# A change to a kernel

A Trainium2 kernel in Tile. Each change is traced through the code before it is run; then its result is given, and at the end why.

## The inputs

From the reference program:

~~~python
D_MODEL = 1024
BATCH = 1
SEQ = 512
DEPTH = 1
DEC_BATCH = 8
DEC_SEQ = 4
PAST_LEN = 4096
PAGE_SIZE = 128
LRU_WIDTH = D_MODEL // 2
LRU_HEADS = 8
LRU_HEAD_DIM = LRU_WIDTH // LRU_HEADS
LRU_CONV = 4
LRU_C = 8.0
SC_WIDTH = D_MODEL // 2
SC_CONV = 3
SSM_WIDTH = D_MODEL // 2
SSM_GROUP = 16
SSM_GROUPS = SSM_WIDTH // SSM_GROUP
SSM_STATE = 64
N_BRANCH = 3
D_FF = 4 * D_MODEL
N_IN = 2 * LRU_WIDTH + 3 * SC_WIDTH + SSM_WIDTH + N_BRANCH * D_MODEL
SPLITS = [LRU_WIDTH, 2 * LRU_WIDTH, 2 * LRU_WIDTH + SC_WIDTH, 2 * LRU_WIDTH + 2 * SC_WIDTH,
          2 * LRU_WIDTH + 3 * SC_WIDTH, 2 * LRU_WIDTH + 3 * SC_WIDTH + SSM_WIDTH]
ALPHA = (2 * DEPTH) ** 0.25
BETA = (8 * DEPTH) ** -0.25
LN_EPS = 1e-5
kernel_name = "hybrid_rglru_shortconv_s5_step"
F32 = jnp.float32
_first_inputs = setup_inputs
_narrow_inputs = setup_inputs
~~~

The reference program's inputs, by name, type and shape:

~~~text
x_prompt: float32 [1, 512, 1024]
x_sample: float32 [8, 4, 1024]
state_lru_conv: float32 [1, 8, 3, 512]
state_lru_h: float32 [1, 8, 512]
state_sconv: float32 [1, 8, 2, 512]
state_ssm_re: float32 [1, 8, 32, 64]
state_ssm_im: float32 [1, 8, 32, 64]
w_in: float32 [1, 1024, 6144]
conv_a_w: float32 [1, 4, 512]
conv_a_b: float32 [1, 512]
gate_x_w: float32 [1, 8, 64, 64]
gate_x_b: float32 [1, 512]
gate_a_w: float32 [1, 8, 64, 64]
gate_a_b: float32 [1, 512]
lru_lambda: float32 [1, 512]
conv_b_w: float32 [1, 3, 512]
ssm_a_re: float32 [1, 32, 64]
ssm_a_im: float32 [1, 32, 64]
ssm_log_dt: float32 [1, 32, 64]
ssm_b_re: float32 [1, 32, 64, 16]
ssm_b_im: float32 [1, 32, 64, 16]
ssm_c_re: float32 [1, 32, 16, 64]
ssm_c_im: float32 [1, 32, 16, 64]
ssm_d: float32 [1, 512]
glu_w: float32 [1, 512, 512]
glu_b: float32 [1, 512]
proj_a: float32 [1, 512, 1024]
proj_b: float32 [1, 512, 1024]
proj_c: float32 [1, 512, 1024]
w_out: float32 [1, 1024, 1024]
ln1_g: float32 [1, 1024]
ln1_b: float32 [1, 1024]
mlp_up: float32 [1, 1024, 4096]
mlp_down: float32 [1, 4096, 1024]
ln2_g: float32 [1, 1024]
ln2_b: float32 [1, 1024]
~~~

## The kernel

This version passes the check below. Parts that the changes do not touch are left out, as marked.

~~~python
import math
from contextlib import ExitStack
import numpy as np
import concourse.bass as bass
import concourse.tile as tile
from concourse import mybir
from concourse._compat import with_exitstack
from concourse.masks import make_identity
F32 = mybir.dt.float32
F32R = mybir.dt.float32r
I32 = mybir.dt.int32
AF = mybir.ActivationFunctionType
ALU = mybir.AluOpType
MUL, ADD, SUB = ALU.mult, ALU.add, ALU.subtract
D = 1024
NB, NS = 8, 4
TS = NB * NS
TP = 512
T = TS + TP
H2 = T // 2
HA = TS + TP // 2
HB = TP // 2
KT = D // 128
NCH = T // 4
ALPHA = 2.0 ** 0.25
EPS = 1e-5
MAGIC = 12582912.0
DFF = 4096
NG = DFF // 512
RAHEAD = 2
W2 = 1
AH1 = 4
CP = {}
# ... lines 34 to 39 left out
NCP = _o
ST = {"lc": 0, "lh": 108, "sc": 144, "sr": 216, "si": 360}
NST = 504
def z_blocks():
    us = [20, 21, 22, 23]
    xy = [b for c in range(4) for b in (c, 4 + c)]
    sb = [8, 9, 10, 11]
    cs = [b for c in range(4) for b in (12 + c, 16 + c)]
    return us, xy, sb, cs
@with_exitstack
def kernel_body(ctx: ExitStack, tc: tile.TileContext, I, O):
    nc = tc.nc
    V, S, G, PE = nc.vector, nc.scalar, nc.gpsimd, nc.tensor
    const = ctx.enter_context(tc.tile_pool(name="const", bufs=1))
    slot = ctx.enter_context(tc.tile_pool(name="slot", bufs=14))
    rawp = ctx.enter_context(tc.tile_pool(name="rawp", bufs=3))
    wp = ctx.enter_context(tc.tile_pool(name="wp", bufs=4))
    tp_ = ctx.enter_context(tc.tile_pool(name="tmp", bufs=4))
    small = ctx.enter_context(tc.tile_pool(name="small", bufs=6))
    psb = ctx.enter_context(tc.tile_pool(name="psb", bufs=4, space=bass.MemoryType.PSUM))
    ph1 = ExitStack()
    s1 = ph1.enter_context(tc.tile_pool(name="s1", bufs=1))
    s2 = ph1.enter_context(tc.tile_pool(name="s2", bufs=2))
    def stile(dt=F32, shape=(128, 4, T), name="s"):
        return slot.tile(list(shape), dt, tag="s", name=name)
    def ttile(n=T, name="t"):
        return tp_.tile([128, n], F32, tag="t", name=name)
    def big():
        return psb.tile([128, 2, 512], F32, tag="big", name="big")
    def flat(ps):
        return ps[:, :, 0:H2]
    def two(ap):
        return ap.rearrange("p (h n) -> p h n", h=2)
    NSUB = I["w"].shape[0]
    wst = {"raw": 0, "sub": 0, "r": {}, "hl": {}, "wp2": None, "cnt": -1, "ahead": 2}
    def w_load(i):
        r = rawp.tile([128, 1024], F32, tag="raw", name="raw")
        nc.sync.dma_start(out=r, in_=I["w"][i])
        wst["r"][i] = r
    def w_raw(i):
        while wst["raw"] <= min(i + RAHEAD, NSUB - 1):
            w_load(wst["raw"])
            wst["raw"] += 1
    def w_split(i):
        w_raw(i)
        r = wst["r"].pop(i)
        pool = wp
        if wst["wp2"] is not None:
            wst["cnt"] += 1
            if wst["cnt"] % (4 + W2) >= 4:
                pool = wst["wp2"]
        h = pool.tile([128, 1024], F32R, tag="wh", name="wh")
        l = pool.tile([128, 1024], F32R, tag="wl", name="wl")
        S.copy(h, r)
        V.tensor_tensor(l, r, h.bitcast(F32), op=SUB)
        wst["hl"][i] = (h, l)
    def wget(i, ahead=None):
        ahead = wst["ahead"] if ahead is None else ahead
        while wst["sub"] <= min(i + ahead, NSUB - 1):
            w_split(wst["sub"])
            wst["sub"] += 1
        return wst["hl"].pop(i)
    cur = [0]
    def wnext(ahead=None):
        r = wget(cur[0], ahead)
        cur[0] += 1
        return r
    def mm3(pairs, first, last, wh, wl, xh, xl):
        for oi, (w, x) in enumerate(((wh, xh), (wh, xl), (wl, xh))):
            for out, a, b in pairs:
                PE.matmul(out, w, x[:, a:b], start=first and oi == 0, stop=last and oi == 2)
    HALVES = ((0, H2), (H2, T))
    PHALVES = ((0, HA), (HA, T))
    def outs_flat(ps):
        return [(ps[:, h, 0:H2], h * H2, (h + 1) * H2) for h in range(2)]
    def outs_p(ps):
        return [(ps[:, 0, 0:HA], 0, HA), (ps[:, 1, TS:HA], HA, T)]
    warm = const.tile([128, 1], F32, name="warm")
    V.memset(warm, 0.0)
    S.activation(warm, warm, AF.Tanh)
    xr = [stile(name="xraw") for _ in range(2)]
    xh = [stile(F32R, name="xh") for _ in range(2)]
    xl = [stile(F32R, name="xl") for _ in range(2)]
    cp = const.tile([128, NCP], F32, name="cp")
    gw = const.tile([128, 2, 4, 128], F32, name="gw")
    def C(n, a=0, b=None):
        o, w = CP[n]
        return cp[:, o + a:o + (w if b is None else b)]
    st = const.tile([128, NST], F32, name="st")
    st_lc = st[:, 0:108].rearrange("p (c b k) -> p c b k", c=4, b=9)
# ... lines 130 to 133 left out
    UW = 384
    wu = {}
    for q in range(4):
        r = rawp.tile([128, 1024], F32, tag="raw", name="raw")
        if q == 0:
            for e in range(2):
                nc.sync.dma_start(out=xr[0][:, e], in_=I["xT"][:, e])
                nc.sync.dma_start(out=r[:, e * UW:(e + 1) * UW], in_=I["w"][q, :, e * UW:(e + 1) * UW])
        else:
            nc.sync.dma_start(out=xr[q // 2][:, 2 * (q % 2):2 * (q % 2) + 2], in_=I["xT"][:, 2 * q:2 * q + 2])
            nc.sync.dma_start(out=r[:, 0:2 * UW], in_=I["w"][q, :, 0:2 * UW])
        h = wp.tile([128, 1024], F32R, tag="wh", name="wh")
        l = wp.tile([128, 1024], F32R, tag="wl", name="wl")
        for e in range(2):
            k = 2 * q + e
            xv, xhv, xlv = (t[k // 4][:, k % 4] for t in (xr, xh, xl))
            ws = slice(e * UW, (e + 1) * UW)
            S.copy(xhv, xv)
            V.tensor_copy(h[:, ws], r[:, ws])
            V.tensor_tensor(l[:, ws], r[:, ws], h[:, ws].bitcast(F32), op=SUB)
            V.tensor_tensor(xlv, xv, xhv.bitcast(F32), op=SUB)
        wu[q] = (h, l)
    wst["raw"] = wst["sub"] = cur[0] = 4
    nc.sync.dma_start(out=cp, in_=I["cp"])
    nc.sync.dma_start(out=gw, in_=I["gw"])
    ident = const.tile([128, 128], F32, name="ident")
    make_identity(nc, ident)
    def X(k):
        return xh[k // 4][:, k % 4], xl[k // 4][:, k % 4]
    U = stile(shape=(128, 16, NCH), name="U")
    us_t = stile(shape=(128, 4, 4, NCH), name="us_t")
    def us_evac(ct, ps):
        for h in range(2):
            src = ps[:, h, 0:H2].rearrange("p (n s) -> p s n", s=4)
            dst = us_t[:, ct, :, h * (NCH // 2):(h + 1) * (NCH // 2)]
            (S.copy if h else V.tensor_copy)(dst, src)
    ups = [big() for _ in range(3)]
    for q in range(4):
        h, l = wu[q]
        for k2 in range(2):
            k = 2 * q + k2
            a, b = X(k)
            for ct in range(3):
                sl = slice(k2 * UW + ct * 128, k2 * UW + ct * 128 + 128)
                mm3(outs_flat(ups[ct]), k == 0, k == KT - 1, h[:, sl], l[:, sl], a, b)
    for ct in range(3):
        us_evac(ct, ups[ct])
    def tt(e, o, a, b, op):
        e.tensor_tensor(o, a, b, op=op)
    def ts(e, o, a, s0, s1_, op0, op1=None):
        if op1 is None:
            e.tensor_scalar(o, a, s0, None, op0=op0)
        else:
            e.tensor_scalar(o, a, s0, s1_, op0=op0, op1=op1)
    def ptile(n, name, dt=F32):
        return const.tile([128, n], dt, name=name)
    scr = {"o": 0}
    def stemp(n):
        o = scr["o"]
        scr["o"] += n
        return scr["t"][:, o:o + n]
    def precise_exp(dst, v, n, name):
        k = stemp(n)
        r = stemp(n)
        ii = ptile(n, name + "i", I32)
        ts(V, r, v, -87.0, 88.0, ALU.max, ALU.min)
        ts(V, k, r, 1.4426950408889634, MAGIC, MUL, ADD)
        ts(V, k, k, MAGIC, None, SUB)
        V.scalar_tensor_tensor(r, k, -0.693359375, r, op0=MUL, op1=ADD)
        V.scalar_tensor_tensor(r, k, 2.12194440e-4, r, op0=MUL, op1=ADD)
        cs = [1.0 / math.factorial(i) for i in range(8)]
        ts(V, dst, r, cs[7], cs[6], MUL, ADD)
        for c in cs[5::-1]:
            tt(V, dst, dst, r, MUL)
            ts(V, dst, dst, c, None, ADD)
        ts(V, ii, k, 127.0, 8388608.0, ADD, MUL)
        tt(V, dst, dst, ii.bitcast(F32), MUL)
    P = {}
    def params():
        scr["t"] = stile(shape=(128, 2176), name="scr")
        ev = stemp(20)
        ex = stemp(20)
        V.tensor_copy(ev[:, 0:16], C("ldt"))
        V.scalar_tensor_tensor(ev[:, 16:20], C("lam"), -1.0, C("lam"), op0=MUL, op1=ALU.min)
        precise_exp(ex, ev, 20, "e0")
        step, e = ex[:, 0:16], ex[:, 16:20]
# ... lines 220 to 232 left out
        V.scalar_tensor_tensor(sp, sp, 2.0, sq, op0=MUL, op1=ADD)
# ... lines 234 to 251 left out
        ts(V, kk, angf, 2.0 / math.pi, MAGIC, MUL, ADD)
        ts(V, kk, kk, MAGIC, None, SUB)
        c1 = float(np.float32(int(math.pi / 2 * 2048) / 2048.0))
        c2_ = math.pi / 2 - c1
# ... lines 256 to 261 left out
        sn = const.tile([128, 8, 16], F32, name="sn")
        cn = const.tile([128, 8, 16], F32, name="cn")
# ... lines 264 to 292 left out
        A_r = const.tile([128, 16, 4], F32, name="A_r")
        A_i = const.tile([128, 16, 4], F32, name="A_i")
        F_r = const.tile([128, 16, 4], F32, name="F_r")
        F_i = const.tile([128, 16, 4], F32, name="F_i")
        u1, u2 = stemp(16), stemp(16)
        def cmul(orr, oi, ar, ai, br, bi):
            tt(V, u1, ar, br, MUL)
            tt(V, u2, ai, bi, MUL)
            tt(V, orr, u1, u2, SUB)
            tt(V, u1, ar, bi, MUL)
            tt(V, u2, ai, br, MUL)
            tt(V, oi, u1, u2, ADD)
# ... lines 305 to 351 left out
    Y = stile(shape=(128, 16, NCH), name="Y")
    zc = stile(shape=(128, 4, 4, NCH), name="zc")
    SU = {}
    ssr = const.tile([128, 16, NB], F32, name="ssr")
    ssi = const.tile([128, 16, NB], F32, name="ssi")
    def ssm_pre(u):
        j0 = 2 * u
        bc = s1.tile([128, 2, 4, 32], F32, tag="bc", name="bc", bufs=2)
        nc.sync.dma_start(out=bc, in_=I["bc"][:, j0:j0 + 2])
        wt = s1.tile([128, 2, 2, 4, 32], F32, tag="wt", name="wt")
        oo = s2.tile([128, 2, 2, 4, 32], F32, tag="oo", name="oo")
        t1 = s1.tile([128, 2, 4, 32], F32, tag="xc", name="sp1")
        t2 = s1.tile([128, 2, 4, 32], F32, tag="xd", name="sp2")
        nci = s2.tile([128, 2, 32], F32, tag="nci", name="nci")
        sh = [128, 2, 4, 32]
        def cb(x):
            return x[:, j0:j0 + 2].unsqueeze(3).to_broadcast(sh)
        def bb(i):
            return bc[:, :, i].unsqueeze(2).to_broadcast(sh)
# ... lines 371 to 386 left out
    def ssm_a(u):
        q = SU[u]
        wt, bc, nci = q["wt"], q["bc"], q["nci"]
        pb = big()
# ... lines 391 to 395 left out
        W = s1.tile([128, 2, 2, 128], F32, tag="W", name="W")
# ... lines 397 to 401 left out
        M = s1.tile([128, 2, 128], F32, tag="M", name="M")
# ... lines 403 to 414 left out
    def ssm_b(u):
        q = SU[u]
        W = q["W"]
        j0 = 2 * u
        sps = []
        pb = big()
# ... lines 421 to 427 left out
        sr, si = sps[0][:, :, NB:], sps[1][:, :, NB:]
        er, ei = P["E_r"][:, j0:j0 + 2], P["E_i"][:, j0:j0 + 2]
        X_ = s1.tile([128, 2, 2, 128], F32, tag="X", name="X")
        a = s1.tile([128, 2, 128], F32, tag="xa", name="xa")
        b = s1.tile([128, 2, 128], F32, tag="xb", name="xb")
        c = s1.tile([128, 2, 128], F32, tag="xc", name="xc")
        d = s1.tile([128, 2, 128], F32, tag="xd", name="xd")
# ... lines 435 to 444 left out
        HP = s2.tile([128, 2, 2, 137], F32, tag="HP", name="HP")
# ... lines 446 to 457 left out
    def ssm_c(u):
        q = SU.pop(u)
        M, oo, HP = q["M"], q["oo"], q["HP"]
        b = big()
        y = b[:, 0, 0:2 * NCH].rearrange("p (j n) -> p j n", j=2)
        for j in range(2):
            PE.matmul(y[:, j], M[:, j], U[:, 2 * u + j], start=True, stop=False)
            PE.matmul(y[:, j], oo[:, 0, j].rearrange("p s c -> p (s c)"), HP[:, 0, j, 0:NCH], start=False, stop=False)
            PE.matmul(y[:, j], oo[:, 1, j].rearrange("p s c -> p (s c)"), HP[:, 1, j, 0:NCH], start=False, stop=True)
        S.activation(Y[:, 2 * u:2 * u + 2], y, AF.Gelu_apprx_tanh)
    def z_move(jj):
        for s in range(4):
            nc.sync.dma_start(out=zc[32 * jj:32 * jj + 32, :, s], in_=Y[32 * s:32 * s + 32, jj:16:4])
    def ssm_state():
# ... lines 472 to 475 left out
        a = s1.tile([128, 16, NB], F32, tag="xa", name="fa")
        b = s1.tile([128, 16, NB], F32, tag="xb", name="fb")
# ... lines 478 to 485 left out
    def z_tile(outs):
        h, l = wnext()
        for k in range(KT):
            a, b = X(k)
            sl = slice(k * 128, k * 128 + 128)
            mm3(outs, k == 0, k == KT - 1, h[:, sl], l[:, sl], a, b)
    ps = big()
# ... lines 493 to 495 left out
    def u_move(jj):
        for sx in range(4):
            nc.sync.dma_start(out=U[32 * sx:32 * sx + 32, jj:16:4], in_=us_t[32 * jj:32 * jj + 32, :, sx])
    SL, SH_, SSC = C("slc"), C("slh"), C("ssc")
# ... lines 500 to 503 left out
    def a_conv(ct, ps):
# ... lines 505 to 512 left out
        def w(k):
            return C("caw", 4 * k + ct, 4 * k + ct + 1)
        acc = ttile(568, "cacc")
        V.tensor_scalar(acc, xp[:, 0:568], w(0), C("cab", ct, ct + 1), op0=MUL, op1=ADD)
        for k in (1, 2):
            V.scalar_tensor_tensor(acc, xp[:, k:568 + k], w(k), acc, op0=MUL, op1=ADD)
        xc = ttile(T, "xc")
        V.scalar_tensor_tensor(xc[:, 0:TS].rearrange("p (b s) -> p b s", b=NB), xs[:, :, 3:7], w(3),
                               acc[:, 0:56].rearrange("p (b k) -> p b k", b=NB)[:, :, 0:4], op0=MUL, op1=ADD)
        V.scalar_tensor_tensor(xc[:, TS:T], xp[:, 59:571], w(3), acc[:, 56:568], op0=MUL, op1=ADD)
        xcs[ct] = xc
    def a_gate(ct):
        xc = xcs.pop(ct)
        hb, c2 = P["hb"], P["c2"]
        tx = ttile(T, "tx")
        for g in range(2):
            ps = big()
            for o, a, b in outs_flat(ps):
                PE.matmul(o, gw[:, g, ct], xc[:, a:b], start=True, stop=True)
            if g == 0:
                S.activation(two(tx), flat(ps), AF.Tanh, bias=hb[:, ct:ct + 1], scale=0.5)
                V.scalar_tensor_tensor(bx[:, ct], tx, 1.0, xc, op0=ADD, op1=MUL)
            else:
                ta = ttile(T, "ta")
                S.activation(two(ta), flat(ps), AF.Tanh, bias=hb[:, 4 + ct:5 + ct], scale=0.5)
                S.activation(aT[:, ct], ta, AF.Tanh, bias=c2[:, ct:ct + 1], scale=c2[:, ct:ct + 1])
    AQ = {}
    def a_sqrt():
        AQ["q"] = stile(name="q")
        S.activation(AQ["q"], aT, AF.Sqrt, scale=-1.0)
    def a_coef(ct):
        r = ttile(T, "r")
        ts(G, r, aT[:, ct], -1.0, 1.0, MUL, ADD)
        V.reciprocal(r, r)
        ts(G, aT[:, ct], r, 2.0, -1.0, MUL, ADD)
        tt(V, r, r, AQ["q"][:, ct], MUL)
        tt(V, bx[:, ct], bx[:, ct], r, MUL)
    def a_scan():
        tm = s1.tile([128, 4, NB], F32, tag="tm", name="tm")
        prev = C("slh").rearrange("p (c b) -> p c b", c=4)
        for s in range(4):
            tt(V, tm, aT[:, :, s:TS:4], prev, MUL)
            prev = bx[:, :, s:TS:4]
            tt(V, prev, tm, prev, ADD)
        S.copy(st_lh[:, :, 0:NB], prev)
        for ct in range(4):
            V.tensor_tensor_scan(bx[:, ct, TS:T], aT[:, ct, TS:T], bx[:, ct, TS:T], 0.0, op0=MUL, op1=ADD)
        S.copy(st_lh[:, :, NB:NB + 1], bx[:, :, T - 1:T])
        AQ["ah"], AQ["al"] = stile(F32R, name="ah"), stile(F32R, name="al")
    def a_out(ct):
        ah, al = AQ["ah"], AQ["al"]
        tt(V, gy[:, ct], gy[:, ct], bx[:, ct], MUL)
        S.copy(ah[:, ct], gy[:, ct])
        tt(V, al[:, ct], gy[:, ct], ah[:, ct].bitcast(F32), SUB)
    side = {}
    def at(i, f, *a):
        side.setdefault(i, []).append((f, a))
    def run_side(i):
        for f, a in side.pop(i, []):
            f(*a)
    U0 = 13
# ... lines 574 to 590 left out
    for ct in range(4):
        ps = big()
        z_tile(outs_p(ps))
        a_conv(ct, ps)
        run_side(ti)
        ti += 1
        ps = big()
        z_tile(outs_flat(ps))
        S.activation(two(gy[:, ct]), flat(ps), AF.Gelu_apprx_tanh)
        run_side(ti)
        ti += 1
    sbt = stile(name="sbt")
    for ct in range(4):
        ps = big()
        z_tile(outs_flat(ps))
        S.copy(two(sbt[:, ct]), flat(ps))
        run_side(ti)
        ti += 1
    bh, bl = stile(F32R, name="bh"), stile(F32R, name="bl")
    for ct in range(4):
        ps = big()
        z_tile(outs_p(ps))
        sc = ttile(T, "sc")
        S.copy(sc[:, 0:TS], ps[:, 0, 0:TS])
        S.copy(two(sc[:, TS:T]), ps[:, :, TS:HA])
        run_side(ti)
        ti += 1
        ps = big()
        z_tile(outs_p(ps))
        up = ttile(562, "up")
        us_ = up[:, 0:48].rearrange("p (b k) -> p b k", b=NB)
        V.tensor_copy(us_[:, :, 0:2], SSC[:, 16 * ct:16 * ct + 16].rearrange("p (b k) -> p b k", b=NB))
        V.memset(up[:, 48:50], 0.0)
        tt(V, us_[:, :, 2:6], ps[:, 0, 0:TS].rearrange("p (b s) -> p b s", b=NB),
           sc[:, 0:TS].rearrange("p (b s) -> p b s", b=NB), MUL)
        tt(V, two(up[:, 50:562]), ps[:, :, TS:HA], two(sc[:, TS:T]), MUL)
        S.copy(st_sc[:, ct, 0:NB], us_[:, :, 4:6])
        S.copy(st_sc[:, ct, NB], up[:, 560:562])
        def w(k):
            return C("cbw", 4 * k + ct, 4 * k + ct + 1)
        acc = ttile(560, "bacc")
        V.tensor_scalar(acc, up[:, 0:560], w(0), None, op0=MUL)
        V.scalar_tensor_tensor(acc, up[:, 1:561], w(1), acc, op0=MUL, op1=ADD)
        vv = ttile(T, "vv")
        V.scalar_tensor_tensor(vv[:, 0:TS].rearrange("p (b s) -> p b s", b=NB), us_[:, :, 2:6], w(2),
                               acc[:, 0:48].rearrange("p (b k) -> p b k", b=NB)[:, :, 0:4], op0=MUL, op1=ADD)
        V.scalar_tensor_tensor(vv[:, TS:T], up[:, 50:562], w(2), acc[:, 48:560], op0=MUL, op1=ADD)
        tt(V, vv, vv, sbt[:, ct], MUL)
        S.copy(bh[:, ct], vv)
        tt(V, bl[:, ct], vv, bh[:, ct].bitcast(F32), SUB)
        run_side(ti)
        ti += 1
    m = [stile(name="m") for _ in range(2)]
    def k4(ps_outs, W, c, kh, kl):
        h, l = W
        for k in range(4):
            sl = slice(k * 256 + c * 128, k * 256 + c * 128 + 128)
            mm3(ps_outs, k == 0, k == 3, h[:, sl], l[:, sl], kh[:, k], kl[:, k])
    def merge(kh, kl, first, out=None):
        nonlocal ti
        W = None
        for mt in range(8):
            g = big()
            z_tile(outs_flat(g))
            if mt % 2 == 0:
                W = wnext()
            p = big()
            k4(outs_flat(p), W, mt % 2, kh, kl)
            th = ttile(T, "th")
            S.activation(two(th), flat(g), AF.Tanh, scale=0.5)
            dst = m[mt // 4][:, mt % 4]
            if first:
                V.scalar_tensor_tensor(two(dst), two(th), 1.0, flat(p), op0=ADD, op1=MUL)
            else:
                V.scalar_tensor_tensor(two(th), two(th), 1.0, flat(p), op0=ADD, op1=MUL)
                tt(G if out is None else V, dst, dst, th, ADD)
            if out is not None:
                hd, ld = (t[mt // 4][:, mt % 4] for t in out)
                S.mul(hd, dst, 0.5)
                V.scalar_tensor_tensor(ld, dst, 0.5, hd.bitcast(F32), op0=MUL, op1=SUB)
            run_side(ti)
            ti += 1
    merge(bh, bl, True)
    merge(AQ["ah"], AQ["al"], False)
    for i in sorted(side):
        run_side(i)
    ph1.close()
    wst["wp2"] = ctx.enter_context(tc.tile_pool(name="wp2", bufs=W2))
    wst["ahead"] = 2 + W2
    zf = zc.rearrange("p c s n -> p c (s n)")
    zh, zl = stile(F32R, name="zh"), stile(F32R, name="zl")
    for ct in range(4):
        S.copy(zh[:, ct], zf[:, ct])
        tt(V, zl[:, ct], zf[:, ct], zh[:, ct].bitcast(F32), SUB)
    ch, cl = stile(F32R, name="ch"), stile(F32R, name="cl")
    W = None
    for ct in range(4):
        if ct % 2 == 0:
            W = wnext()
        ps = big()
        k4(outs_flat(ps), W, ct % 2, zh, zl)
        th = ttile(T, "th")
        S.activation(two(th), flat(ps), AF.Tanh, bias=P["hb"][:, 8 + ct:9 + ct], scale=0.5)
        V.scalar_tensor_tensor(th, th, 1.0, zf[:, ct], op0=ADD, op1=MUL)
        tv = th.rearrange("p (s n) -> p n s", s=4)
        cv, dv = (t[:, ct].rearrange("p (n s) -> p n s", s=4) for t in (ch, cl))
        S.mul(cv, tv, 0.5)
        V.scalar_tensor_tensor(dv, tv, 0.5, cv.bitcast(F32), op0=MUL, op1=SUB)
    mh = [stile(F32R, name="mh") for _ in range(2)]
    ml = [stile(F32R, name="ml") for _ in range(2)]
    merge(ch, cl, False, (mh, ml))
    nc.sync.dma_start(out=O["st"], in_=st)
    x1 = [stile(name="x1") for _ in range(2)]
    for a in range(2):
        nc.sync.dma_start(out=x1[a][:, :, 0:HA], in_=I["xT"][:, 4 * a:4 * a + 4, 0:HA])
    xtok = stile(shape=(128, 2, 1024), name="xtok")
    nc.sync.dma_start(out=xtok, in_=I["xB"].rearrange("(t p) d -> p t d", t=2))
    x1h = [stile(F32R, name="x1h") for _ in range(2)]
    x1l = [stile(F32R, name="x1l") for _ in range(2)]
    def pair_ap(t, mp, a, b):
        return t[mp // 2][:, 2 * (mp % 2):2 * (mp % 2) + 2, a:b]
    TOK = ((0, 32), (32, 160), (160, 288), (288, 416), (416, 544))
    L = {}
    epst = const.tile([128, 1], F32, name="epst")
    V.memset(epst, EPS)
    l1g = const.tile([128, 8], F32, name="l1g")
    ts(V, l1g, C("l1g"), -0.5, None, MUL)
    def ln_T(t):
        c0, c1 = TOK[t]
        n = c1 - c0
        tp = big()
        for ft in range(8):
            o = 128 * (ft % 4)
            PE.transpose(tp[0:n, ft // 4, o:o + 128], x1[ft // 4][:, ft % 4, c0:c1], ident)
        bs = small.tile([128, 2, 6], F32, tag="bs", name="bs")
        for h in range(2):
            V.bn_stats(bs[0:n, h], tp[0:n, h])
        L[t] = [n, tp, bs]
    def ln_rstd(n, bs):
        mv = small.tile([128, 2], F32, tag="mv", name="mv")
        V.bn_aggr(mv[0:n], bs[0:n])
        rs = small.tile([128, 4], F32, tag="rs", name="rs")
        v, y, q, nm = (rs[0:n, i:i + 1] for i in range(4))
        mu = mv[0:n, 0:1]
        S.activation(y, mv[0:n, 1:2], AF.Sqrt, bias=epst[0:n])
        ts(V, v, mv[0:n, 1:2], EPS, None, ADD)
        V.reciprocal(y, y)
        V.scalar_tensor_tensor(q, y, v, y, op0=MUL, op1=MUL)
        V.scalar_tensor_tensor(y, q, 3.0, y, op0=SUB, op1=MUL)
        return mu, y, nm
    def ln1_N(t):
        n, tp, bs = L[t]
        mu, y, nm = ln_rstd(n, bs)
        V.scalar_tensor_tensor(nm, mu, -1.0, y, op0=MUL, op1=MUL)
        xn = stile(shape=(128, 2, 512), name="xn")
        S.activation(xn[0:n], tp[0:n], AF.Identity, bias=nm, scale=y)
        L[t] = [n, xn]
    def ln1_B(t):
        n, xn = L.pop(t)
        c0, c1 = TOK[t]
        tq = big()
        for ft in range(8):
            o = 128 * (ft % 4)
            PE.transpose(tq[:, ft // 4, o:o + n], xn[0:n, ft // 4, o:o + 128], ident[0:n, 0:n])
        for ft in range(8):
            o = 128 * (ft % 4)
            dst, src = x1[ft // 4][:, ft % 4, c0:c1], tq[:, ft // 4, o:o + n]
            if ft % 2:
                S.activation(dst, src, AF.Identity, bias=C("l1b", ft, ft + 1), scale=l1g[:, ft:ft + 1])
            else:
                V.tensor_scalar(dst, src, l1g[:, ft:ft + 1], C("l1b", ft, ft + 1), op0=MUL, op1=ADD)
        for a in range(2):
            S.copy(x1h[a][:, :, c0:c1], x1[a][:, :, c0:c1])
            tt(G, x1l[a][:, :, c0:c1], x1[a][:, :, c0:c1], x1h[a][:, :, c0:c1].bitcast(F32), SUB)
    def kmm(outs, W, nk, kw, c, xs, k0, K):
        h, l = W
        for k in range(nk):
            sl = slice(k * kw + c, k * kw + c + 128)
            kk = k0 + k
            mm3(outs, kk == 0, kk == K - 1, h[:, sl], l[:, sl], xs[0][kk // 4][:, kk % 4], xs[1][kk // 4][:, kk % 4])
    def tokmm(out, W, xs, k0, K, c0, first):
        h, l = W
        for k in range(2):
            kk = k0 + k
            xa, xb = (x[kk // 4][:, kk % 4, c0:c0 + 128] for x in xs)
            sl = slice(512 * k, 512 * k + 512)
            for oi, (x, w) in enumerate(((xa, h), (xa, l), (xb, h))):
                PE.matmul(out, x, w[:, sl], start=first and kk == 0 and oi == 0, stop=kk == K - 1 and oi == 2)
    def wo_A():
        for mp in range(4):
            ps = big()
            for e in range(2):
                kmm([(ps[:, e, 0:HA], 0, HA)], wnext(), KT, 128, 0, (mh, ml), 0, KT)
            r = pair_ap(x1, mp, 0, HA)
            V.scalar_tensor_tensor(r, r, ALPHA, ps[:, :, 0:HA], op0=MUL, op1=ADD)
    bsB = [small.tile([128, 2, 6], F32, tag="bs", name="bs") for _ in range(2)]
    wob = {}
    def wo_B(i):
        c, q = divmod(i, 4)
        if q == 0:
            wob[c] = big()
        W = wnext()
        for t in range(2):
            tokmm(wob[c][:, t], W, (mh, ml), 2 * q, KT, HA + 128 * t, True)
        if q == 3:
            for t in range(2):
                r = xtok[:, t, 512 * c:512 * c + 512]
                V.scalar_tensor_tensor(r, r, ALPHA, wob[c][:, t], op0=MUL, op1=ADD)
                V.bn_stats(bsB[t][:, c], r)
            if c == 1:
                for t in range(2):
                    L[3 + t] = [128, xtok[:, t].rearrange("p (h n) -> p h n", h=2), bsB[t]]
    wo_A()
    wst["ahead"] = AH1
    sides = {0: [(ln_T, 0), (ln1_N, 0), (ln_T, 1), (ln1_N, 1)], 1: [(ln_T, 2), (ln1_N, 2)], 2: [(ln1_B, 0)],
             3: [(ln1_B, 1)], 4: [(ln1_B, 2)]}
    for i in range(8):
        wo_B(i)
        for f, a in sides.get(i, []):
            f(a)
    gb = stile(shape=(128, 2, 1024), name="gb")
    nc.sync.dma_start(out=gb, in_=I["ln2"].partition_broadcast(128))
    ts(G, gb[:, 0], gb[:, 0], -0.5, None, MUL)
    fs = {}
    def up_tile(g, f, lo, hi):
        if g not in fs:
            fs[g] = ([stile(F32R, name="fh")], [stile(F32R, name="fl")])
        fh, fl = fs[g][0][0], fs[g][1][0]
        ps = big()
        t = ttile(T, "rl")
        tv = t[:, 0:hi - lo]
        if hi - lo == T:
            kmm(outs_flat(ps), wnext(), KT, 128, 0, (x1h, x1l), 0, KT)
            S.activation(two(tv), flat(ps), AF.Relu)
        else:
            kmm([(ps[:, 0, 0:hi - lo], lo, hi)], wnext(), KT, 128, 0, (x1h, x1l), 0, KT)
            S.activation(tv, ps[:, 0, 0:hi - lo], AF.Relu)
        tt(V, tv, tv, tv, MUL)
        S.copy(fh[:, f, lo:hi], tv)
        tt(V, fl[:, f, lo:hi], tv, fh[:, f, lo:hi].bitcast(F32), SUB)
    def down(g):
        for mp in range(4):
            W = wnext()
            for e in range(2):
                ps = big()
                kmm(outs_flat(ps), W, 4, 256, 128 * e, fs[g], 0, 4)
                dst = two(x1[mp // 2][:, 2 * (mp % 2) + e])
                V.scalar_tensor_tensor(dst, dst, ALPHA if g == 0 else 1.0, flat(ps), op0=MUL, op1=ADD)
        fs.pop(g)
    sides = {0: [(ln1_N, 3), (ln1_N, 4)], 3: [(ln1_B, 3)], 4: [(ln1_B, 4)]}
    for i in range(8):
        up_tile(i // 4, i % 4, 0, HA)
        for f, a in sides.get(i, []):
            f(a)
    wst["ahead"] = 2 + W2
    for i in range(8):
        up_tile(i // 4, i % 4, HA, T)
    for g in range(2, NG):
        down(g - 2)
        for f in range(4):
            up_tile(g, f, 0, T)
    def downh(Ws, g, a, b, ln=()):
        n = b - a
        for mp in range(4):
            ps = big()
            for e in range(2):
                kmm([(ps[:, e, 0:n], a, b)], Ws[mp], 4, 256, 128 * e, fs[g], 0, 4)
            r = pair_ap(x1, mp, a, b)
            V.tensor_tensor(r, r, ps[:, :, 0:n], op=ADD)
            if mp < len(ln):
                ln_T(ln[mp])
                ln2_N(ln[mp])
    def ln2_N(t):
        n, *tp, bs = L.pop(t)
        if len(tp) == 1:
            tp = (tp[0][0:n, 0], tp[0][0:n, 1]) if t == 0 else tp[0]
        c0, c1 = TOK[t]
        mu, y, nm = ln_rstd(n, bs)
        if t in (1, 2):
            V.scalar_tensor_tensor(nm, mu, -1.0, y, op0=MUL, op1=MUL)
        yo = stile(shape=(128, 2, 512), name="yo")
        if t in (1, 2):
            S.activation(yo[0:n], tp[0:n], AF.Identity, bias=nm, scale=y)
            tt(G, yo[0:n], yo[0:n], gb[0:n, 0].rearrange("p (h n) -> p h n", h=2), MUL)
            tt(G, yo[0:n], yo[0:n], gb[0:n, 1].rearrange("p (h n) -> p h n", h=2), ADD)
            nc.gpsimd.dma_start(out=O["y"][c0:c1], in_=yo[0:n].rearrange("p h n -> p (h n)"))
        else:
            for h in range(2):
                v = yo[0:n, h]
                V.scalar_tensor_tensor(v, tp[h], mu, gb[0:n, 0, 512 * h:512 * h + 512], op0=SUB, op1=MUL)
                V.scalar_tensor_tensor(v, v, y, gb[0:n, 1, 512 * h:512 * h + 512], op0=MUL, op1=ADD)
                nc.sync.dma_start(out=O["y"][c0:c1, 512 * h:512 * h + 512], in_=v)
    def wslot():
        i = cur[0]
        cur[0] += 1
        assert wst["sub"] == i
        w_raw(i)
        wst["sub"] += 1
        r = wst["r"].pop(i)
        t = stile(F32R, shape=(128, 2, 1024), name="w7")
        S.copy(t[:, 0], r)
        V.tensor_tensor(t[:, 1], r, t[:, 0].bitcast(F32), op=SUB)
        return t[:, 0], t[:, 1]
    def toklast(out, c, c0):
        for e in range(2):
            h, l = W7[2 * c + e]
            for k in range(4):
                xa, xb = (x[0][:, k, c0:c0 + 128] for x in fs[g7])
                sl = slice(256 * k, 256 * k + 256)
                for oi, (x, w) in enumerate(((xa, h), (xa, l), (xb, h))):
                    PE.matmul(out[:, 256 * e:256 * e + 256], x, w[:, sl], start=False, stop=e == 1 and k == 3 and oi == 2)
    g6, g7 = NG - 2, NG - 1
    W6 = [wnext(0) for _ in range(4)]
    downh(W6, g6, 0, HA)
    W7 = [wslot() for _ in range(4)]
    downh(W7, g7, 0, HA)
    downh(W6, g6, HA, T, (1, 2, 0))
    for t in (3, 4):
        c0, c1 = TOK[t]
        ps = [big() for _ in range(2)]
        bs = small.tile([128, 2, 6], F32, tag="bs", name="bs")
        for c in range(2):
            for ft in range(4):
                PE.matmul(ps[c][:, 0, 128 * ft:128 * ft + 128], x1[c][:, ft, c0:c1], ident, start=ft == 0, stop=False)
            toklast(ps[c][:, 0], c, c0)
            V.bn_stats(bs[:, c], ps[c][:, 0])
        L[t] = [128, ps[0][:, 0], ps[1][:, 0], bs]
        ln2_N(t)
def _layout(i):
    f = np.float32
    def A(n):
        return np.asarray(i[n], dtype=f)
    x = np.concatenate([A("x_sample").reshape(TS, D), A("x_prompt").reshape(TP, D)], axis=0)
    xT = x.T.reshape(KT, 128, T).transpose(1, 0, 2)
    w_in = A("w_in")[0]
    def k8(w, cols):
        return w[:, cols].reshape(8, 128, -1).transpose(1, 0, 2).reshape(128, -1)
    def blk(w, b):
        return k8(w, slice(128 * b, 128 * b + 128))
    def k4(w, c):
        return w[:, 256 * c:256 * c + 256].reshape(4, 128, 256).transpose(1, 0, 2).reshape(128, 1024)
    us, xy, sb, cs = z_blocks()
    subs = []
    u3 = w_in[:, 128 * us[0]:128 * us[0] + 384].reshape(4, 2, 128, 384).transpose(0, 2, 1, 3).reshape(4, 128, 768)
    for q in range(4):
        subs.append(np.concatenate([u3[q], np.zeros((128, 256), f)], axis=1))
    subs.append(blk(w_in, us[3]))
    for b in xy + sb + cs:
        subs.append(blk(w_in, b))
    pj = {"a": A("proj_a")[0], "b": A("proj_b")[0], "c": A("proj_c")[0]}
    def merge(base, p):
        for mt in range(8):
            subs.append(blk(w_in, base + mt))
            if mt % 2 == 0:
                subs.append(k4(p, mt // 2))
    merge(32, pj["b"])
    merge(24, pj["a"])
    glu = A("glu_w")[0]
    for c in range(2):
        subs.append(k4(glu, c))
    merge(40, pj["c"])
    wo = A("w_out")[0]
    for b in range(8):
        subs.append(blk(wo, b))
    for c in range(2):
        for q in range(4):
            t = wo[256 * q:256 * q + 256, 512 * c:512 * c + 512]
            subs.append(t.reshape(2, 128, 512).transpose(1, 0, 2).reshape(128, 1024))
    mu, md = A("mlp_up")[0], A("mlp_down")[0]
    def ups(g):
        for b in range(4):
            subs.append(blk(mu, 4 * g + b))
    def downs(g):
        for c in range(4):
            subs.append(k4(md[512 * g:512 * g + 512], c))
    for _ in range(2):
        ups(0)
        ups(1)
    for g in range(2, NG):
        downs(g - 2)
        ups(g)
    downs(NG - 2)
    downs(NG - 1)
    w = np.stack(subs)
    def fm(v):
        return v.reshape(-1, 128).T
    def gp(v):
        return v.reshape(16, 128).T
    cols = {
        "caw": np.concatenate([fm(A("conv_a_w")[0, k]) for k in range(4)], axis=1),
        "cab": fm(A("conv_a_b")[0]), "gxb": fm(A("gate_x_b")[0]), "gab": fm(A("gate_a_b")[0]),
        "lam": fm(A("lru_lambda")[0]),
        "cbw": np.concatenate([fm(A("conv_b_w")[0, k]) for k in range(3)], axis=1),
        "glb": fm(A("glu_b")[0]), "l1g": fm(A("ln1_g")[0]), "l1b": fm(A("ln1_b")[0]),
        "slc": A("state_lru_conv")[0].reshape(NB, 3, 4, 128).transpose(3, 2, 0, 1).reshape(128, 96),
        "slh": A("state_lru_h")[0].reshape(NB, 4, 128).transpose(2, 1, 0).reshape(128, 32),
        "ssc": A("state_sconv")[0].reshape(NB, 2, 4, 128).transpose(3, 2, 0, 1).reshape(128, 64),
        "are": gp(A("ssm_a_re")[0]), "aim": gp(A("ssm_a_im")[0]), "ldt": gp(A("ssm_log_dt")[0]),
        "d": np.tile(A("ssm_d")[0].reshape(16, 32).T, (4, 1)),
        "h0r": A("state_ssm_re")[0].reshape(NB, 16, 128).transpose(2, 1, 0).reshape(128, 128),
        "h0i": A("state_ssm_im")[0].reshape(NB, 16, 128).transpose(2, 1, 0).reshape(128, 128),
    }
    cp = np.concatenate([cols[n] for n in CP], axis=1)
    gw = np.zeros((2, 4, 2, 64, 2, 64), f)
    for g, n in enumerate(("gate_x_w", "gate_a_w")):
        a = A(n)[0].reshape(4, 2, 64, 64)
        for e in range(2):
            gw[g, :, e, :, e, :] = a[:, e]
    gw = gw.reshape(2, 4, 128, 128).transpose(2, 0, 1, 3)
    bc = np.zeros((2, 64, 16, 4, 2, 16), f)
    for q, (n, tr) in enumerate((("ssm_b_re", 0), ("ssm_b_im", 0), ("ssm_c_re", 1), ("ssm_c_im", 1))):
        a = A(n)[0]
        if tr:
# ... lines 1004 to 1007 left out
    bc = bc.reshape(128, 16, 4, 32)
    ln2 = np.stack([A("ln2_g")[0], A("ln2_b")[0]])
    d = {"xT": xT, "xB": x[HA:], "w": w, "cp": cp, "gw": gw, "bc": bc, "ln2": ln2}
    return {k: np.ascontiguousarray(v) for k, v in d.items()}
def _unlayout(y, st):
    lc = st[:, 0:108].reshape(128, 4, 9, 3).transpose(2, 3, 1, 0).reshape(9, 3, 512)
    lh = st[:, 108:144].reshape(128, 4, 9).transpose(2, 1, 0).reshape(9, 512)
    sc = st[:, 144:216].reshape(128, 4, 9, 2).transpose(2, 3, 1, 0).reshape(9, 2, 512)
    sr = st[:, 216:360].reshape(128, 16, 9).transpose(2, 1, 0).reshape(9, 32, 64)
    si = st[:, 360:504].reshape(128, 16, 9).transpose(2, 1, 0).reshape(9, 32, 64)
    ys, yp = y[:TS].reshape(NB, NS, D), y[TS:].reshape(1, TP, D)
    states = (lc, lh, sc, sr, si)
    return (yp, ys) + tuple(np.ascontiguousarray(s[8:9][None]) for s in states) + \
        tuple(np.ascontiguousarray(s[0:8][None]) for s in states)
def kernel(**inputs):
    import concourse.bacc as _bacc
    from concourse.bass_utils import run_bass_kernel_spmd as _run
    nc = _bacc.Bacc("TRN2", target_bir_lowering=False, num_devices=1)
    lay = _layout(inputs)
    arrays = {f"in_{k}_dram": v for k, v in lay.items()}
    I = {k: nc.dram_tensor(f"in_{k}_dram", v.shape, F32, kind="ExternalInput").ap() for k, v in lay.items()}
    O = {
        "y": nc.dram_tensor("out_0_dram", (T, D), F32, kind="ExternalOutput").ap(),
        "st": nc.dram_tensor("out_1_dram", (128, NST), F32, kind="ExternalOutput").ap(),
# ... lines 1032 to 1034 left out
    r = _run(nc, [arrays], core_ids=[0])
    return _unlayout(np.asarray(r.results[0]["out_0_dram"]), np.asarray(r.results[0]["out_1_dram"]))
~~~

## The check

Each version is built for the chip and then run in the instruction-level simulator with its race detector on. The run must end, and the outputs must be finite and agree with the reference within bounds. A version can fail by a data race, a semaphore race, a deadlock, NaN or inf, wrong values, a read of memory that it has not written, or a refusal by the build. The simulator fills memory that was never written with NaN and refuses most reads of bytes that still belong to an earlier tile. Tile gives a tile its slot at its first write; tiles of one tag take their slots in the order in which the code first writes them, while other ready work may be reordered; a deadlock over slots is found when the kernel is built.

## Change 1, to the kernel above

~~~diff
--- before.py
+++ after.py
@@ -71,7 +71,7 @@
     def two(ap):
         return ap.rearrange("p (h n) -> p h n", h=2)
     NSUB = I["w"].shape[0]
-    wst = {"raw": 0, "sub": 0, "r": {}, "hl": {}, "wp2": None, "cnt": -1, "ahead": 2}
+    wst = {"raw": 0, "sub": 0, "r": {}, "hl": {}, "wp2": None, "cnt": -1, "ahead": 2, "lim": NSUB}
     def w_load(i):
         r = rawp.tile([128, 1024], F32, tag="raw", name="raw")
         nc.sync.dma_start(out=r, in_=I["w"][i])
@@ -83,6 +83,11 @@
     def w_split(i):
         w_raw(i)
         r = wst["r"].pop(i)
+        h, l = wtile()
+        S.copy(h, r)
+        V.tensor_tensor(l, r, h.bitcast(F32), op=SUB)
+        wst["hl"][i] = (h, l)
+    def wtile():
         pool = wp
         if wst["wp2"] is not None:
             wst["cnt"] += 1
@@ -90,12 +95,10 @@
                 pool = wst["wp2"]
         h = pool.tile([128, 1024], F32R, tag="wh", name="wh")
         l = pool.tile([128, 1024], F32R, tag="wl", name="wl")
-        S.copy(h, r)
-        V.tensor_tensor(l, r, h.bitcast(F32), op=SUB)
-        wst["hl"][i] = (h, l)
+        return h, l
     def wget(i, ahead=None):
         ahead = wst["ahead"] if ahead is None else ahead
-        while wst["sub"] <= min(i + ahead, NSUB - 1):
+        while wst["sub"] <= min(i + ahead, wst["lim"] - 1):
             w_split(wst["sub"])
             wst["sub"] += 1
         return wst["hl"].pop(i)
@@ -675,6 +678,8 @@
     for i in sorted(side):
         run_side(i)
     ph1.close()
+    srp = ctx.enter_context(tc.tile_pool(name="srp", bufs=1))
+    upp = ctx.enter_context(tc.tile_pool(name="upp", bufs=1))
     wst["wp2"] = ctx.enter_context(tc.tile_pool(name="wp2", bufs=W2))
     wst["ahead"] = 2 + W2
     zf = zc.rearrange("p c s n -> p c (s n)")
@@ -828,27 +833,140 @@
         tt(V, tv, tv, tv, MUL)
         S.copy(fh[:, f, lo:hi], tv)
         tt(V, fl[:, f, lo:hi], tv, fh[:, f, lo:hi].bitcast(F32), SUB)
-    def down(g):
-        for mp in range(4):
-            W = wnext()
-            for e in range(2):
-                ps = big()
-                kmm(outs_flat(ps), W, 4, 256, 128 * e, fs[g], 0, 4)
-                dst = two(x1[mp // 2][:, 2 * (mp % 2) + e])
-                V.scalar_tensor_tensor(dst, dst, ALPHA if g == 0 else 1.0, flat(ps), op0=MUL, op1=ADD)
-        fs.pop(g)
     sides = {0: [(ln1_N, 3), (ln1_N, 4)], 3: [(ln1_B, 3)], 4: [(ln1_B, 4)]}
     for i in range(8):
         up_tile(i // 4, i % 4, 0, HA)
         for f, a in sides.get(i, []):
             f(a)
-    wst["ahead"] = 2 + W2
+    wst["lim"] = cur[0] + 8
     for i in range(8):
         up_tile(i // 4, i % 4, HA, T)
+    X1 = [[t[i] for t in (x1h, x1l)] for i in range(2)]
+    N1, N2 = slice(0, H2), slice(H2, T)
+    Tt = [stile(F32R, shape=(128, 2, 4, H2), name="Tt") for _ in range(4)]
+    def t_make():
+        sr = srp.tile([128, 2, 4, H2], F32, tag="sr", name="sr")
+        u, v = sr[:, 0], sr[:, 1]
+        def put(i, t):
+            S.copy(Tt[i][:, 0], t)
+            V.tensor_tensor(Tt[i][:, 1], t, Tt[i][:, 0].bitcast(F32), op=SUB)
+        tt(V, u, x1[0][:, :, N2], x1[0][:, :, N1], SUB)
+        put(0, u)
+        tt(V, v, x1[1][:, :, N2], u, SUB)
+        put(1, v)
+        tt(V, u, x1[1][:, :, N2], x1[0][:, :, N2], SUB)
+        put(2, u)
+        tt(V, v, x1[1][:, :, N1], v, SUB)
+        put(3, v)
+    def B(i, n):
+        return [x[:, :, n] for x in X1[i]]
+    def Tx(i):
+        return [Tt[i][:, 0], Tt[i][:, 1]]
+    wq = {"prep": [], "n": 0, "live": 0, "t": []}
+    def pump():
+        while wq["live"] < 4 + W2 and wq["n"] < len(wq["prep"]):
+            wq["t"].append(wq["prep"][wq["n"]]())
+            wq["n"] += 1
+            wq["live"] += 1
+    def take():
+        pump()
+        return wq["t"].pop(0)
+    def done():
+        wq["live"] -= 1
+        pump()
+    def raw(i, j):
+        w_raw(j)
+        return wst["r"][i]
+    def split(src, n=1024):
+        h, l = wtile()
+        S.copy(h[:, 0:n], src)
+        V.tensor_tensor(l[:, 0:n], src, h[:, 0:n].bitcast(F32), op=SUB)
+        return h, l
+    def add_plain(i):
+        wq["prep"].append(lambda: split(raw(i, i)))
+    def add_pair(i):
+        sd = {}
+        def p_s():
+            a, b = raw(i, i), raw(i + 1, i)
+            sr = srp.tile([128, 2048], F32, tag="sr", name="sr")
+            A11, A12, A21, A22 = a[:, 0:512], a[:, 512:], b[:, 0:512], b[:, 512:]
+            S1, S2, S3, S4 = (sr[:, 512 * q:512 * q + 512] for q in range(4))
+            tt(G, S1, A21, A22, ADD)
+            tt(G, S2, S1, A11, SUB)
+            tt(G, S3, A11, A21, SUB)
+            tt(G, S4, A12, S2, SUB)
+            sd["s"] = sr
+            return split(sr[:, 0:1024])
+        wq["prep"] += [lambda: split(raw(i, i)), p_s, lambda: split(raw(i + 1, i)[:, 512:], 512),
+                       lambda: split(sd["s"][:, 1024:])]
+    def prod(out, W, o, x, first, last):
+        h, l = W
+        for k in range(4):
+            sl = slice(o + 128 * k, o + 128 * k + 128)
+            for oi, (w, y) in enumerate(((h, x[0]), (h, x[1]), (l, x[0]))):
+                PE.matmul(out, w[:, sl], y[:, k], start=first and k == 0 and oi == 0, stop=last and k == 3 and oi == 2)
+    def up_pair(g, q):
+        if g not in fs:
+            fs[g] = ([stile(F32R, name="fh")], [stile(F32R, name="fl")])
+        fh, fl = fs[g][0][0], fs[g][1][0]
+        pa, pb = big(), big()
+        al, ga, be, de = pa[:, 0, 0:H2], pa[:, 1, 0:H2], pb[:, 0, 0:H2], pb[:, 1, 0:H2]
+        t = [ttile(T, "rl") for _ in range(2)]
+        pp = upp.tile([128, 2, H2], F32, tag="pp", name="pp")
+        p1, p5 = pp[:, 0], pp[:, 1]
+        Wa = take()
+        prod(al, Wa, 0, B(0, N1), True, True)
+        S.copy(p1, al)
+        Ws = take()
+        prod(ga, Ws, 0, Tx(0), True, True)
+        S.copy(p5, ga)
+        prod(be, Ws, 512, Tx(1), True, True)
+        done()
+        Wz = take()
+        prod(de, Wz, 0, Tx(3), True, True)
+        done()
+        u = upp.tile([128, H2], F32, tag="u", name="u")
+        tt(V, u, be, p1, ADD)
+        prod(al, Wa, 512, B(1, N1), False, True)
+        done()
+        S.activation(t[0][:, N1], al, AF.Relu)
+        Wt = take()
+        prod(ga, Wt, 512, B(1, N2), False, True)
+        tt(V, t[0][:, N2], ga, u, ADD)
+        prod(be, Wt, 0, Tx(2), False, True)
+        done()
+        tt(V, p1, be, p1, ADD)
+        tt(V, t[1][:, N1], de, p1, ADD)
+        tt(V, t[1][:, N2], p1, p5, ADD)
+        for e in range(2):
+            f, v = 2 * q + e, t[e]
+            w = v[:, N2] if e == 0 else v
+            S.activation(w, w, AF.Relu)
+            S.activation(v, v, AF.Square)
+            S.copy(fh[:, f], v)
+            tt(V, fl[:, f], v, fh[:, f].bitcast(F32), SUB)
+    def down_mp(g, mp, W):
+        for e in range(2):
+            ps = big()
+            kmm(outs_flat(ps), W, 4, 256, 128 * e, fs[g], 0, 4)
+            dst = two(x1[mp // 2][:, 2 * (mp % 2) + e])
+            V.scalar_tensor_tensor(dst, dst, ALPHA if g == 0 else 1.0, flat(ps), op0=MUL, op1=ADD)
+    t_make()
+    base = cur[0]
     for g in range(2, NG):
-        down(g - 2)
-        for f in range(4):
-            up_tile(g, f, 0, T)
+        for q in range(2):
+            add_plain(base)
+            add_plain(base + 1)
+            add_pair(base + 2)
+            base += 4
+    for g in range(2, NG):
+        for q in range(2):
+            for mp in (2 * q, 2 * q + 1):
+                down_mp(g - 2, mp, take())
+                done()
+            up_pair(g, q)
+        fs.pop(g - 2)
+    cur[0] = base
     def downh(Ws, g, a, b, ln=()):
         n = b - a
         for mp in range(4):
@@ -899,6 +1017,8 @@
                 sl = slice(256 * k, 256 * k + 256)
                 for oi, (x, w) in enumerate(((xa, h), (xa, l), (xb, h))):
                     PE.matmul(out[:, 256 * e:256 * e + 256], x, w[:, sl], start=False, stop=e == 1 and k == 3 and oi == 2)
+    wst["sub"] = cur[0]
+    wst["lim"] = NSUB
     g6, g7 = NG - 2, NG - 1
     W6 = [wnext(0) for _ in range(4)]
     downh(W6, g6, 0, HA)
@@ -967,8 +1087,11 @@
         ups(0)
         ups(1)
     for g in range(2, NG):
-        downs(g - 2)
-        ups(g)
+        for q in range(2):
+            for c in (2 * q, 2 * q + 1):
+                subs.append(k4(md[512 * (g - 2):512 * (g - 1)], c))
+            for b in (2 * q, 2 * q + 1):
+                subs.append(blk(mu, 4 * g + b))
     downs(NG - 2)
     downs(NG - 1)
     w = np.stack(subs)
~~~

### Trace

1. Hunks in order.
- `wst` gains `"lim"`, and `wget` stops at `wst["lim"] - 1`.
- `w_split` hands its tile creation to the new `wtile()`: tags `wh`/`wl` in `wp` (4 bufs) and `wp2` (1 buf), chosen by `cnt`.
- After `ph1.close()` come pools `srp` and `upp`, bufs 1 each.
- `down` goes. In come `Tt` (four tiles of tag "s"), `t_make` (tag "sr"), the weight queue `wq`, `add_plain`, `add_pair` (tag "sr" again), `prod`, `up_pair` (tags "s", "big", "t", "pp", "u") and `down_mp`.
- `wst["sub"]` and `"lim"` are reset before `W6`.
- `_layout` interleaves two `downs` columns with two `ups` blocks.

2. Refactor of `w_split`: `h, l = wtile()`, then the same copy and subtract. The tiles, pools and `cnt` steps are unchanged. With `lim = cur[0] + 8` set before the eight second-half `up_tile` calls, `sub` stops at `cur[0] + 8`, which is `base`. No split is made and then lost, because all eight are consumed by `wnext`.

3. Weight order. `_layout` appends per g and q: k4 columns 2q and 2q+1 of g-2, then blocks 2q and 2q+1 of g. The queue does `add_plain(base)`, `add_plain(base + 1)`, `add_pair(base + 2)`, `base += 4`. These agree. Each `take()` has its match: two for `down_mp`, then `Wa`, `Ws`, `Wz`, `Wt`.

4. Is the seven-product algebra right? `blk` puts K rows 0-511 in columns 0-511, so A11, A12, A21, A22 are as named. S1 = A21+A22, S2 = S1-A11, S3 = A11-A21, S4 = A12-S2. `t_make` gives T1 = B12-B11, T2 = B22-T1, T3 = B22-B12, and B21-T2.
- `al`: A11·B11 + A12·B21 = C11.
- `ga`: S1·T1 + S4·B22, and `u` is S2·T2 + P1, so the sum is C12.
- `be` after `Tx(2)` adds S3·T3. With P1 and `de` = A22(B21-T2) it gives C21, and with `p5` it gives C22.

The values are right.

5. PSUM. `al`, `ga`, `be`, `de` each lie in their own bank (272 fp32 = 1088 B). On the chip, later `prod(..., False, True)` calls accumulate over bits that the first call set; the Trainium skill's PSUM page says such a matmul adds where the bit is set, and that hardware allows a synchronised read in the middle of a group. `p1`, `p5` and `u` are taken before the second product. Each VectorE add has at most one PSUM input, and GpSimd reads only SBUF.

6. Space. The pools opened after `ph1.close()` hold sr 8704 + pp 2176 + u 1088 + wp2 8192 = 20160 B. Counting only the printed tiles, the closed `s1` holds bc 2048, wt 2048, xc 1024, xd 1024, W 2048, M 1024, X 2048, xa 1024, xb 1024 and tm 128, and `s2` holds 2 × (2048 + 256 + 2192). Together that is about 22.4 KB. The new pools fit in what was freed.

7. Are there enough slots of tag "s"? The pool has `bufs=14`. Tiles live at `t_make()`, with their last readers:
- `x1`: 2, read to the end.
- `x1h`, `x1l`: 4, read by `B(...)` in every `up_pair`.
- `gb`: 1, loaded before `up_tile` and read in `ln2_N`.
- `fs[0]`: 2, until `down_mp(0, 3, ...)`.
- `fs[1]`: 2, until `down_mp(1, 3, ...)`.

That makes 11. `xtok` and the `xn` tiles of tokens 3 and 4 are finished by then, and so are `mh`/`ml`. `Tt` wants 4 more, so 15 against 14. Tt[0], Tt[1] and Tt[2] get slots. Tt[3], first written by `put(3, v)`, needs one to be released. The old code never exceeded this: `down(g - 2)` ended before `fs[g]` was opened, and there was no `Tt`.

8. Too few slots only stalls, if other work can free one. Which release comes first? Everything but `fs[0]` lasts longer: `fs[1]` is read by `down_mp(1, ...)` at g = 3, and `Tt[0..2]` are read by `up_pair` up to g = 7. So Tt[3] waits for all four `down_mp(0, mp, ...)`. In the code mp 2 and 3 follow `up_pair(2, 0)`, which itself reads `Tx(3)`. Tile may move ready work ahead, so the question is whether mp 2 and 3 can become ready without Tt[3].

9. First, their other needs. WAR on `x1`: the last read in `t_make` is `tt(V, v, x1[1][:, :, N1], v, SUB)`, which does not need Tt[3]. PSUM: `pa` and `pb` hold two "big" buffers and two remain for `ps`. Neither of these blocks.

10. Next, their weights. The prep list starts:
- 0: plain for mp 0
- 1: plain for mp 1
- 2: `Wa`
- 3: `p_s`, giving `Ws`
- 4: `Wz`
- 5: `Wt` from `sd["s"]`
- 6: plain for mp 2
- 7: plain for mp 3

Each first-writes a `wh` tile, four of every five in `wp` and one in `wp2`. First writes of one tag follow code order. Of preps 3 and 5, two apart, at most one falls in `wp2`, so at least one is in `wp`. Of 6 and 7, likewise, at least one is in `wp`. Hence at least one of preps 6 and 7 must have its `wh` written after a `wh` of prep 3 or 5, whatever the phase of `cnt`.

11. What do preps 3 and 5 need? `p_s` makes `sr = srp.tile([128, 2048], F32, tag="sr", name="sr")`, and both splits read that tile. `srp` has `bufs=1`, and the earlier holder of "sr" is the tile in `t_make`. That one is released only after its last readers, which are in `put(3, v)`: `S.copy(Tt[i][:, 0], t)` and the subtract that follows, both with `v = sr[:, 1]`. Those write Tt[3], which has no slot.

12. The ring closes. Tt[3]'s slot needs `fs[0]` released. That needs `down_mp(0, 2)` and `down_mp(0, 3)`. At least one of their weights needs the `wh` of `Ws` or `Wt` written first. That needs the second `sr` tile, which needs the first `sr` released by `put(3)`, which needs Tt[3]'s slot. Reordering opens no link, since each is a slot order, a release or a data read. No other tile of tag "s" can be released before it.

13. Could the count be one too high? `gb` is first written by its DMA before `fs[0]` in code order, and `ln2_N` reads `gb[0:n, 0]` at the end, so it holds a slot. `x1l` is read as `x[1]` in `prod`. All 15 stand. Beyond this, `fs[2]` would open before `fs[0]` is finished, raising the demand to 17.

14. Remaining places. `raw(i + 1, i)` finds i+1 loaded, because `w_raw(i)` loads up to i+2; three raw buffers cover i to i+2. `cur[0] = base` and `wst["sub"] = cur[0]` satisfy `assert wst["sub"] == i` in `wslot`, after `W6` advances both by 4. The left-out lines in `params` and the ssm functions do not bear on the ring.

15. Weighing: algebra, layout and space hold. The slot ring of steps 7 to 12 is certain on every schedule and is met while the kernel is built, before any value exists. The forecast is a deadlock over slots.

Verdict before the run: it deadlocks (chance of passing: 4 in 100).

### Result

The version deadlocked.

~~~text
DeadlockException: Deadlock detected!
Tile Tt_6145 (needed by I-6157, InstTensorCopy from kernel.py::851) is waiting for a slot of tag 's' of pool 'slot' (bufs=14); all of that tag's slots are held by Tt_6142, Tt_6143, Tt_6144, fh_5522, fh_5711, fl_5523, fl_5712, gb_5519, x1_4963, x1_4964, x1h_4969, x1h_4970, x1l_4971, x1l_4972.
Tile sr_6177 (needed by I-6178, InstTensorTensor from kernel.py::185) is waiting for a slot of tag 'sr' (without tag= or offset=, a tile's tag is its name) of pool 'srp' (bufs=1); all of that tag's slots are held by sr_6146.
Tile raw_6298 (needed by I-6299, InstDMACopy from kernel.py::77) is waiting for a slot of tag 'raw' (without tag= or offset=, a tile's tag is its name) of pool 'rawp' (bufs=3); all of that tag's slots are held by raw_6159, raw_6165, raw_6171.
If the tiles on a line above must be live at the same time, raise bufs= for their tag or give some of them another tag.
  line 1156, in kernel: with tile.TileContext(nc) as tc:
~~~

## Why change 1 failed

Another version passed the same check. Against the failing version (the hunks that bear on the fault; one other is left out):

~~~diff
--- before.py
+++ after.py
@@ -813,9 +813,6 @@
         wo_B(i)
         for f, a in sides.get(i, []):
             f(a)
-    gb = stile(shape=(128, 2, 1024), name="gb")
-    nc.sync.dma_start(out=gb, in_=I["ln2"].partition_broadcast(128))
-    ts(G, gb[:, 0], gb[:, 0], -0.5, None, MUL)
     fs = {}
     def up_tile(g, f, lo, hi):
         if g not in fs:
@@ -1019,6 +1019,9 @@
                     PE.matmul(out[:, 256 * e:256 * e + 256], x, w[:, sl], start=False, stop=e == 1 and k == 3 and oi == 2)
     wst["sub"] = cur[0]
     wst["lim"] = NSUB
+    gb = stile(shape=(128, 2, 1024), name="gb")
+    nc.sync.dma_start(out=gb, in_=I["ln2"].partition_broadcast(128))
+    ts(G, gb[:, 0], gb[:, 0], -0.5, None, MUL)
     g6, g7 = NG - 2, NG - 1
     W6 = [wnext(0) for _ in range(4)]
     downh(W6, g6, 0, HA)
~~~

The message's ring starts at tag "s", where fifteen tiles are wanted from 14 slots. Live at `t_make()` are two `x1`, four `x1h`/`x1l`, `gb`, `fs[0]` and `fs[1]` (four tiles) and four `Tt`. The message lists 14 holders and `Tt_6145` waiting; its first writer I-6157 is an InstTensorCopy, likely `S.copy(Tt[i][:, 0], t)` in `put(3, v)`.

Until that copy and the subtract run, `sr_6146` still has readers to come and is not released, so `sr_6177` of `p_s` has no slot in `srp` (bufs=1). `p_s` is to read the raws at `base + 2` and `base + 3`, which with `base + 4` likely are the three holders that keep `raw_6298` (likely `base + 5`, the weight of `down_mp(0, 3)`) waiting. Only that last `down_mp` releases `fs[0]`, the earliest slot that could serve Tt[3]. The deciding rule, in the message and the check: a tile waits until a slot of its tag is released.

In the passing kernel `gb` stood in the same place, but without `Tt` the tiles live at this point numbered 11 of 14.

The repair deletes the early `gb = stile(...)` and allocates it after the loop, before `W6`. The peak at `t_make()` is then 2 + 4 + 4 + 4 = 14, so Tt[3] gets a slot. This cures the shortage; the `gb` move alone was not run.

On a chip. The build stops while the instructions are being ordered, so no program exists and nothing reaches a chip.

The trace in hindsight. The forecast was right. Step 7 decided it, 15 tiles against 14 slots, and step 12 closed the ring.

Step 9 is false at "Neither of these blocks": `pb` is first written by `prod(be, Ws, 512, Tx(1), True, True)`, whose `Ws` comes from the stuck `sr`, and the "big" tiles of mp 2 and 3 come later in that tag's order. This only adds a link.

Step 14 saw the three raw buffers only for `p_s` and missed the raw link that the message prints; step 10's `wh` link stands but is not printed. The result settles the doubts of steps 8 and 13. The extra demand in step 13 persists in the passing version (16 against 14, without `gb`), where `fs[2]` can wait. No step rested on left-out lines.

To carry over. When a change adds long-lived tiles to a shared tag, count every live tile of that tag at the new first write, including early-loaded constants such as `gb`, and follow what must run before the earliest one is released. Check whether that work itself waits, through single-buffer scratch tiles or load rings, on the tile that lacks a slot.
